# A change to a kernel

A Trainium2 kernel in Tile. Each change is traced through the code before it is run; then its result is given, and at the end why.

## The inputs

From the reference program:

~~~python
D_MODEL = 1024
BATCH = 1
SEQ = 512
DEPTH = 1
N_MEM = 256
N_BRANCH = 4
W_BRANCH = D_MODEL // 2
POOL_WINDOWS = (2, 4, 8, 16)
POOL_GROUP = W_BRANCH // len(POOL_WINDOWS)
DIL_GROUPS = ((128, 1), (512, 4), (2048, 16))
ATT_HEADS = 8
ATT_HEAD_DIM = W_BRANCH // ATT_HEADS
SSM_GROUP = 16
SSM_GROUPS = W_BRANCH // SSM_GROUP
SSM_STATE = 64
SGU_CHUNK = 128
SGU_GROUPS = 4
SGU_GROUP_DIM = W_BRANCH // SGU_GROUPS
X_HEADS = 4
X_HEAD_DIM = 128
D_FF = 4 * D_MODEL
REL_BUCKETS = 32
REL_MAX_DIST = 2048
EPS = 1e-6
NEG_INF = -1e30
N_ATT_COLS = 3 * len(DIL_GROUPS) * W_BRANCH
OFF_POOL = 0
OFF_ATT = OFF_POOL + W_BRANCH
OFF_SSM = OFF_ATT + N_ATT_COLS
OFF_SGU = OFF_SSM + W_BRANCH
OFF_GATE = OFF_SGU + 2 * W_BRANCH
IN_WIDTH = OFF_GATE + N_BRANCH * D_MODEL
kernel_name = 'hybrid_gated_parallel_mixer_block'
~~~

The reference program's inputs, by name, type and shape:

~~~text
x: float32 [1, 512, 1024]
mem: float32 [1, 256, 1024]
rel_bias: float32 [32, 24]
g_mix_pre: float32 [1, 1024]
g_mix_post: float32 [1, 1024]
w_in: float32 [1, 1024, 10752]
gate_b: float32 [1, 4, 1024]
pool_w: float32 [1, 4, 128, 128]
pool_scale: float32 [1, 512]
a_re: float32 [1, 32, 64]
a_im: float32 [1, 32, 64]
log_dt: float32 [1, 32]
b_re: float32 [1, 32, 64, 16]
b_im: float32 [1, 32, 64, 16]
c_re: float32 [1, 32, 16, 64]
c_im: float32 [1, 32, 16, 64]
d_skip: float32 [1, 512]
w_glu: float32 [1, 512, 512]
b_glu: float32 [1, 512]
sgu_ln_g: float32 [1, 512]
sgu_ln_b: float32 [1, 512]
w_s: float32 [1, 4, 128, 128]
b_s: float32 [1, 4, 128]
w_up: float32 [1, 4, 512, 1024]
w_out: float32 [1, 1024, 1024]
g_x_pre: float32 [1, 1024]
g_x_post: float32 [1, 1024]
g_mem: float32 [1, 1024]
w_cq: float32 [1, 1024, 512]
w_ckv: float32 [1, 1024, 1024]
w_co: float32 [1, 512, 1024]
g_ff_pre: float32 [1, 1024]
g_ff_post: float32 [1, 1024]
w_ff1: float32 [1, 1024, 4096]
w_ff2: float32 [1, 4096, 1024]
~~~

## The kernel

This version passes the check below. Parts that the changes do not touch are left out, as marked.

~~~python
from contextlib import ExitStack
import numpy as np
import concourse.bass as bass
import concourse.tile as tile
from concourse import mybir
from concourse._compat import with_exitstack
F32 = mybir.dt.float32
F32R = mybir.dt.float32r
AF = mybir.ActivationFunctionType
ALU = mybir.AluOpType
P = 128
T = 512
D = 1024
EPS = 1e-6
NEG = -1e30
HEADS = 8
NPAIR = 4
NST = 16
NPRE = 5
DILS = (1, 4, 16)
BANDS = (128, 128, 32)
OFF_POOL = 0
OFF_Q = 512
OFF_K = OFF_Q + 1536
OFF_V = OFF_K + 1536
OFF_SSM = 5120
OFF_SGU = OFF_SSM + 512
OFF_GATE = OFF_SGU + 1024
V_GMIX, V_GMEM, V_GATEB, V_POOLS, V_DSK, V_BGLU, V_ARE, V_AIM, V_LDT = 0, 8, 16, 48, 52, 56, 60, 76, 92
NV = 108
R_MIXPOST, R_XPRE, R_XPOST, R_FFPRE, R_FFPOST, R_LN, R_BS = range(7)
C_ID, C_TRI, C_CNT, C_SEL = 0, 128, 256, 320
NC_ = 320 + 512
INV2PI = float(np.float32(1.0 / (2.0 * np.pi)))
MAGIC = float(np.float32(1.5 * 2.0 ** 23))
PI2_1 = 6.28125
PI2_2 = float(np.round((2.0 * np.pi - 6.28125) * 2.0 ** 19) / 2.0 ** 19)
PI2_3 = float(np.float32(2.0 * np.pi - PI2_1 - PI2_2))
PI_LIM = float(np.float32(3.1415925))
HALF_PI = float(np.float32(np.pi / 2))
def chunk_order():
    o = [("L", "w_in", OFF_SSM), ("L", "w_in", OFF_SSM + 128), ("L", "w_in", OFF_POOL + 384), ("L", "w_in", OFF_POOL + 256)]
    o += [("L", "w_in", OFF_POOL + 128), ("L", "w_in", OFF_POOL)]
    o += [("R", "w_in", k, OFF_SGU + 512) for k in range(4)]
    o += [("L", "w_in", OFF_SGU + 128 * c) for c in range(4)]
    def gates(b):
        r = []
        for cp in range(4):
            r += [("L", "w_in", OFF_GATE + b * D + 128 * c) for c in (2 * cp, 2 * cp + 1)]
            r += [("U", "w_up", b, cp)]
        return r
    o += gates(0)
    o += [("L", "w_in", OFF_SSM + 256), ("L", "w_in", OFF_SSM + 384)]
    o += gates(3)
    for g in range(3):
        o += [("R", "w_in", k, OFF_V + 512 * g) for k in range(4)]
    for hp in range(NPAIR):
        for g in range(3):
            o += [("L", "w_in", OFF_Q + 512 * g + 128 * hp), ("L", "w_in", OFF_K + 512 * g + 128 * hp)]
    o += [("U", "w_glu", 0, cp) for cp in range(2)]
    o += gates(2)
    o += gates(1)
    early = [("P", "w_ff1", 128 * c) for c in range(NPRE)]
    for h in range(2):
        for k in range(4):
            o += [("R", "w_out", k, 512 * h)]
            if (h, k) in ((0, 1), (0, 2), (0, 3)):
                o += [early.pop(0)]
    o += [("L", "w_ckv", 128 * c) for c in range(4)]
    for k in range(4):
        o += [("R", "w_ckv", k, 512)]
        if k in (1, 3):
            o += [early.pop(0)]
    o += [("L", "w_cq", 128 * c) for c in range(4)]
    o += [("R", "w_co", k, 512 * h) for k in range(2) for h in range(2)]
    o += [("L", "w_ff1", 128 * c) for c in range(NPRE, 32)]
    o += [("R", "w_ff2", k, 512 * h) for h in range(2) for k in range(16)]
    return o
def host_chunk(w, d):
    if d[0] in "LP":
        return w[:, d[2]:d[2] + 128].reshape(8, 128, 128).transpose(1, 0, 2)
    if d[0] == "U":
        return w[d[2]][:, d[3] * 256:d[3] * 256 + 256].reshape(4, 128, 2, 128).transpose(1, 2, 0, 3)
    return w[d[2] * 256:d[2] * 256 + 256, d[3]:d[3] + 512].reshape(2, 128, 512).transpose(1, 0, 2)
@with_exitstack
def body(ctx: ExitStack, tc: tile.TileContext, xT, xn, memT, wch, vec, rows, cst, biasT, poolw, wsT, bst, cbd, out):
    nc = tc.nc
    ctx.enter_context(tc.manual_schedule())
    order = chunk_order()
    NGEN = 56
    WB = 5
    RB = 3
    LA = 3
    PER = 6
    NWARM = 12
    con = ctx.enter_context(tc.tile_pool(name="con", bufs=1))
    wraw = ctx.enter_context(tc.tile_pool(name="wraw", bufs=RB))
    whl = ctx.enter_context(tc.tile_pool(name="whl", bufs=WB))
    hp_ = ctx.enter_context(tc.tile_pool(name="hp", bufs=1))
    gen = ctx.enter_context(tc.tile_pool(name="gen", bufs=NGEN))
    sm = ctx.enter_context(tc.tile_pool(name="sm", bufs=24))
    ps = ctx.enter_context(tc.tile_pool(name="ps", bufs=8, space=bass.MemoryType.PSUM))
    act, dve, pool, pe, sp = nc.scalar, nc.vector, nc.gpsimd, nc.tensor, nc.sync
    def G(name, dt=F32, shape=None):
        return gen.tile(shape or [P, 512], dt, name=name, tag="g")
    def S(name, n=16, dt=F32):
        return sm.tile([P, n], dt, name=name, tag="s")
    def bank(name):
        return ps.tile([P, 512], F32, name=name, tag="b")
    def f32(a):
        return a.bitcast(F32)
    def acopy(o, i, scale=1.0):
        act.activation(out=o, in_=i, func=AF.Copy, scale=scale)
    def lo_of(lo, hi, src, scale=1.0):
        if isinstance(scale, float) and scale == 1.0:
            dve.tensor_sub(out=lo, in0=src, in1=f32(hi))
        else:
            dve.scalar_tensor_tensor(out=lo, in0=src, scalar=scale, in1=f32(hi), op0=ALU.mult, op1=ALU.subtract)
    fore, back = [], []
    def tick(ahead=True):
        if ahead:
            pump()
        for q in (fore, back):
            for g in list(q):
                if next(g, "end") == "end":
                    q.remove(g)
    def later(g):
        fore.append(g)
    def now(g):
        if next(g, "end") != "end":
            fore.append(g)
    def finish(g):
        while g in fore or g in back:
            tick()
    def drain():
        while fore:
            tick()
    def split(hi, lo, src, scale=1.0):
        acopy(hi, src, scale)
        yield
        lo_of(lo, hi, src, scale)
        yield
    raws, queue, pre, at = [], [], [], [0, 0, 0, 0]
    def fetch(parts=1):
        raw = wraw.tile([P, 1024], F32, name="wr", tag="wr")
        for i in range(parts):
            c = slice(1024 * i // parts, 1024 * (i + 1) // parts)
            sp.dma_start(out=raw[:, c], in_=wch[at[0]][:, c])
        raws.append(raw)
        at[0] += 1
    def issue(parts=1):
        raw = raws.pop(0)
        if order[at[1]][0] == "P":
            pre.append([])
            for i in range(2):
                c = slice(512 * i, 512 * i + 512)
                hi, lo = G("ph", F32R), G("pl", F32R)
                acopy(hi, raw[:, c])
                dve.tensor_sub(out=lo, in0=raw[:, c], in1=f32(hi))
                pre[-1].append((hi, lo))
            at[1] += 1
            return
        hi = whl.tile([P, 1024], F32R, name="wh", tag="wh")
        lo = whl.tile([P, 1024], F32R, name="wl", tag="wl")
        for i in range(parts):
            c = slice(1024 * i // parts, 1024 * (i + 1) // parts)
            acopy(hi[:, c], raw[:, c])
            dve.tensor_sub(out=lo[:, c], in0=raw[:, c], in1=f32(hi[:, c]))
        queue.append((hi, lo))
        at[1] += 1
    def pump():
        if at[1] < len(order) and (order[at[1]][0] == "P" or len(queue) < min(LA, WB - at[3])):
            while len(raws) < 1:
                fetch()
            issue()
        while at[0] < min(len(order), at[1] + RB - 1):
            fetch()
    def chunk(*d, keep=0):
        while order[at[2]][0] == "P":
            at[2] += 1
        assert order[at[2]] == d, (order[at[2]], d)
        at[2] += 1
        at[3] = keep
        while not queue:
            pump()
        at[3] = keep + 1
        hi, lo = queue.pop(0)
        v, n = {"L": ("p (k c) -> p k c", {"k": 8}), "U": ("p (c k m) -> p c k m", {"c": 2, "k": 4}),
                "R": ("p (k c) -> p k c", {"k": 2})}[d[0]]
        return hi.rearrange(v, **n), lo.rearrange(v, **n)
    def mm3(o, lh, ll, rh, rl, start, stop):
        pe.matmul(out=o, lhsT=lh, rhs=rh, start=start, stop=False)
        pe.matmul(out=o, lhsT=lh, rhs=rl, start=False, stop=False)
        pe.matmul(out=o, lhsT=ll, rhs=rh, start=False, stop=stop)
    def proj(d, ah, al, n=T):
        wh, wl = chunk(*d)
        b = bank("pj")
        for k in range(8):
            mm3(b[:, :n], wh[:, k], wl[:, k], ah(k), al(k), k == 0, k == 7)
            if k == 3 and n == T:
                tick()
        tick()
        return b
    ct = con.tile([P, NC_], F32, name="ct")
    vt = con.tile([P, NV], F32, name="vt")
    ident = ct[:, C_ID:C_ID + 128]
    ones = con.tile([P, P], F32, name="ones")
    mhalf = con.tile([P, 16], F32, name="mhalf")
    mone = con.tile([P, 16], F32, name="mone")
    econ = con.tile([P, 16], F32, name="econ")
    rs0 = con.tile([P, 4], F32, name="rs0")
    selr = con.tile([16, 512], F32R, name="selr")
    gbh = con.tile([P, 32], F32, name="gbh")
    bgh = con.tile([P, 4], F32, name="bgh")
    hh = hp_.tile([P, 8, T], F32R, name="hh", tag="hh")
    hl = hp_.tile([P, 8, T], F32R, name="hl", tag="hl")
    def kth(t):
        return lambda k: t[:, k]
    def gx(k):
        return vt[:, V_GMIX + k:V_GMIX + k + 1]
    xk = [G("xk") for k in range(8)]
    xh = [G("xh", F32R) for k in range(8)]
    xl = [G("xl", F32R) for k in range(8)]
    sp.dma_start(out=vt, in_=vec)
    sp.dma_start(out=xk[0], in_=xT[:, 0])
    fetch(2)
    for k in range(1, 8):
        sp.dma_start(out=xk[k], in_=xT[:, k])
    for _ in range(2):
        fetch()
    sp.dma_start(out=ct, in_=cst)
    fetch()
    dve.memset(ones, 1.0)
    dve.memset(mhalf, -0.5)
    dve.memset(mone, -1.0)
    dve.memset(econ, float(np.float32(np.e)))
    acopy(rs0, ones[:, 0:4])
    wu = bank("wu")
    for _ in range(NWARM):
        pe.matmul(out=wu[:, 0:P], lhsT=ones, rhs=ones, start=True, stop=True)
    def xsplit(k):
        acopy(xh[k], xk[k], gx(k))
        lo_of(xl[k], xh[k], xk[k], gx(k))
    xsplit(0)
    issue(2)
    for k in range(1, 8):
        xsplit(k)
    issue(2)
    def rstd(o, ss, n, scale):
        v = S("var")
        dve.tensor_scalar(out=v[:, :n], in0=ss, scalar1=scale, scalar2=EPS, op0=ALU.mult, op1=ALU.add)
        pool.tensor_tensor(out=o, in0=v[:, :n], in1=mhalf[:, :n], op=ALU.pow)
    def sums(b, acc, nt):
        for i in range(nt):
            pe.matmul(out=b[:, i:i + 1], lhsT=acc[:, i * P:(i + 1) * P], rhs=ones[:, 0:1], start=True, stop=True)
    def spread(b, nt, rs):
        rstd(rs[:, :nt], b[:, :nt], nt, 1.0 / D)
        dg = G("dg")
        for i in range(nt):
            dve.tensor_scalar(out=dg[:, i * P:(i + 1) * P], in0=ident, scalar1=rs[:, i:i + 1], scalar2=None, op0=ALU.mult)
        return dg
    def spread_mm(r, dg, nt):
        for i in range(nt):
            pe.matmul(out=r[:, i * P:(i + 1) * P], lhsT=ones, rhs=dg[:, i * P:(i + 1) * P], start=True, stop=True)
    mag = con.tile([P, NST], F32, name="mag")
    Mc = con.tile([P, NST, 9], F32, name="Mc")
    Ms = con.tile([P, NST, 9], F32, name="Ms")
    Cp = [G(f"Cp{i}", F32, [P, 8, 2, 32]) for i in range(2)]
    EC = G("EC", F32, [P, NST, 32])
    ES = G("ES", F32, [P, NST, 32])
    def ts(o, a, s1, op0, s2=None, op1=None):
        if s2 is None:
            pool.tensor_scalar(out=o, in0=a, scalar1=s1, scalar2=None, op0=op0)
        else:
            pool.tensor_scalar(out=o, in0=a, scalar1=s1, scalar2=s2, op0=op0, op1=op1)
    def tt(o, a, b, op):
        pool.tensor_tensor(out=o, in0=a, in1=b, op=op)
    MUL, ADD, SUB = ALU.mult, ALU.add, ALU.subtract
    seeded = []
    def ssm_params():
        wk = G("wk", F32, [P, 32, 16])
        ids = iter(range(32))
        def N():
            return wk[:, next(ids)]
        are, aim, ldt = (vt[:, c:c + 16] for c in (V_ARE, V_AIM, V_LDT))
        lre, dt, a, th = N(), N(), N(), N()
        ts(lre, are, -1e-4, ALU.min)
        tt(dt, econ, ldt, ALU.pow)
        tt(a, lre, dt, MUL)
        tt(th, aim, dt, MUL)
        an = G("an", F32, [P, 3, 144])
        ang, kf, ab = an[:, 0], an[:, 1], an[:, 2]
        a3 = ang.rearrange("p (j l) -> p j l", l=9)
        for lv in range(9):
            ts(a3[:, :, lv], th, float(1 << lv), MUL)
        ts(kf, ang, INV2PI, MUL)
        ts(kf, kf, MAGIC, ADD)
        ts(kf, kf, -MAGIC, ADD)
        for c in (PI2_1, PI2_2, PI2_3):
            ts(ab, kf, -c, MUL)
            tt(ang, ang, ab, ADD)
        ts(ang, ang, PI_LIM, ALU.min, -PI_LIM, ALU.max)
        hs, ab0 = N(), N()
        ts(hs, a3[:, :, 0], 0.5, MUL)
        yield
        ts(ab, ang, 0.0, ALU.max, -1.0, MUL)
        ts(kf, ang, 0.0, ALU.min, HALF_PI, ADD)
        tt(ab, ab, kf, ADD)
        act.activation(out=Ms.rearrange("p j l -> p (j l)"), in_=ang, func=AF.Sin)
        act.activation(out=Mc.rearrange("p j l -> p (j l)"), in_=ab, func=AF.Sin)
        act.activation(out=hs, in_=hs, func=AF.Sin)
        yield
# ... lines 313 to 380 left out
    def ssm_u(i, b, r=None, wait=0):
        u = G("u")
        if r is None:
            acopy(u, b)
        else:
            dve.tensor_mul(out=u, in0=b, in1=r)
            yield
        for _ in range(wait):
            yield
        uh, ul = G("uh", F32R), G("ul", F32R)
        acopy(uh, u)
        yield
        dve.tensor_sub(out=ul, in0=u, in1=f32(uh))
        u_t[i] = u
        yield
        for q in range(4):
            s = G("U", F32R, [96, 512])
            sl = slice(32 * q, 32 * q + 32)
            for n, v in enumerate((uh, ul, uh)):
                sp.dma_start(out=f32(s[32 * n:32 * n + 32]), in_=f32(v[sl]))
            ust[4 * i + q] = s
        yield
    hs_ = {}
    def ssm_tile(j):
# ... lines 405 to 427 left out
        U = ust.pop(j)
# ... lines 429 to 476 left out
    def ssm():
        live, wait = [], 6
        j = 0
        while j < NST or live:
            if j < NST and wait <= 0 and j in ust and seeded:
                live.append(ssm_tile(j))
                j += 1
                wait = PER
            wait -= 1
            for g in list(live):
# ... lines 487 to 489 left out
    def branch():
        return [G(f"bh{k}", F32R) for k in range(4)], [G(f"bl{k}", F32R) for k in range(4)]
# ... lines 492 to 517 left out
    def first(i):
        wh, wl = chunk(*order[i])
        b = bank(f"f{i}")
        for k in range(8):
            mm3(b, wh[:, k], wl[:, k], xh[k], xl[k], k == 0, k == 7)
            if k == 3 and i > 0:
                tick()
        if i > 0:
            tick()
        return b
    def start():
# ... lines 529 to 549 left out
        R = G("R")
# ... lines 551 to 553 left out
        def h_(k):
            hk[k] = G("hk")
            dve.scalar_tensor_tensor(out=hk[k], in0=xk[k], scalar=gx(k), in1=R, op0=MUL, op1=MUL)
            acopy(hh[:, k], hk[k])
        def l_(k):
            lo_of(hl[:, k], hh[:, k], hk.pop(k))
        now(ssm_u(0, fb[0], R))
        h_(0)
        yield
        now(ssm_u(1, fb[1], R, 14))
        h_(1)
        l_(0)
        back.append(ssm())
        acopy(selr, ct[0:16, C_SEL:C_SEL + 512])
        yield
        for k in range(2, 9):
            if k < 8:
                h_(k)
            l_(k - 1)
            if 2 <= k < 6:
                while fb[k] is None:
                    yield
                pg.append(pool_group(5 - k, fb[k], R, k * 2))
                now(pg[-1])
            yield
    pg = []
    params = ssm_params()
    next(params)
    st_gen = start()
    fb = [None] * 6
    fb[0] = first(0)
    next(st_gen)
    sp.dma_start(out=pw, in_=poolw)
    back.append(st_gen)
    for i in range(1, 6):
        fb[i] = first(i)
    dve.tensor_scalar(out=gbh, in0=vt[:, V_GATEB:V_GATEB + 32], scalar1=0.5, scalar2=None, op0=MUL)
    dve.tensor_scalar(out=bgh, in0=vt[:, V_BGLU:V_BGLU + 4], scalar1=0.5, scalar2=None, op0=MUL)
    def row(r, n=D, off=0):
        t = [G("row") for _ in range(n // 512)]
        for i, x in enumerate(t):
            sp.dma_start(out=x, in_=rows[r, off + 512 * i:off + 512 * i + 512].partition_broadcast(P))
        return t
    ln = row(R_LN)
    bs_row = row(R_BS, 512)[0]
    wsm = G("wsm", F32, [P, 4, 128])
    sp.dma_start(out=wsm, in_=wsT)
    vf = {}
    def seg(a, i):
        return lambda k: a[:, k, P * i:P * i + P]
    def xseg(a, i):
        return lambda k: a[k][:, P * i:P * i + P]
    def stride4(a, r):
        return lambda k: a[:, k].rearrange("p (l r) -> p r l", r=4)[:, r]
    def natural(descs, cols, sink):
        banks, n = [None] * len(cols), len(descs)
        for c, d in enumerate(descs):
            wh, wl = chunk(*d)
            for i, (ah, al) in enumerate(cols):
                if c == 0:
                    banks[i] = bank("nat")
                for kk in range(2):
                    k = 2 * c + kk
                    mm3(banks[i], ah(k), al(k), wh[:, kk], wl[:, kk], k == 0, k == 2 * n - 1)
                if i % 2 == 1:
                    tick()
                if c == n - 1:
                    later(sink(i, banks[i]))
    def sgu_v(i, b):
        v = G(f"vf{i}")
        act.activation(out=v, in_=b, func=AF.Gelu_apprx_tanh, scale=rs0[:, i:i + 1])
        yield
        st, mv, rs = S("st"), S("mv"), S("rs")
        dve.bn_stats(out=st[:, :6], in_=v)
        dve.bn_aggr(out=mv[:, :2], in_=st[:, :6])
        yield
        rstd(rs[:, :1], mv[:, 1:2], 1, 1.0)
        dve.scalar_tensor_tensor(out=v, in0=v, scalar=mv[:, 0:1], in1=ln[0], op0=SUB, op1=MUL)
        yield
        dve.scalar_tensor_tensor(out=v, in0=v, scalar=rs[:, 0:1], in1=ln[1], op0=MUL, op1=ADD)
        vf[i] = v
        yield
    natural([("R", "w_in", k, OFF_SGU + 512) for k in range(4)], [(xseg(xh, i), xseg(xl, i)) for i in range(4)], sgu_v)
    finish(st_gen)
    tri = ct[:, C_TRI:C_TRI + 128]
    dve.tensor_mul(out=wsm, in0=wsm, in1=tri.unsqueeze(1).to_broadcast([P, 4, 128]))
    da = branch()
    def sgu_u(c, b):
        ug = G("ug")
        act.activation(out=ug, in_=b, func=AF.Gelu_apprx_tanh)
        yield
        while len(vf) < 4:
            yield
        for _ in range(8 + 3 * c):
            yield
        sv = bank("sv")
        for i in range(4):
            pe.matmul(out=sv[:, P * i:P * i + P], lhsT=vf[i][:, P * c:P * c + P], rhs=wsm[:, c], start=True, stop=True)
        yield
        t = G("svt")
        dve.tensor_add(out=t.rearrange("p (n t) -> p n t", n=4), in0=sv.rearrange("p (n t) -> p n t", n=4),
                       in1=bs_row[:, P * c:P * c + P].unsqueeze(1).to_broadcast([P, 4, P]))
        yield
        dve.tensor_mul(out=t, in0=t, in1=ug)
        yield
        yield from split(da[0][c], da[1][c], t)
    for c in range(4):
        later(sgu_u(c, proj(("L", "w_in", OFF_SGU + 128 * c), kth(hh), kth(hl))))
    merged = {}
    def gates(bi, br, last=None):
        bh, bl = br
        for cp in range(4):
            gt = {}
            def gate(c, b):
                gt[c] = G("gt")
                act.activation(out=gt[c], in_=b, func=AF.Tanh, scale=0.5, bias=gbh[:, 8 * bi + c:8 * bi + c + 1])
                yield
            def up(c, b, gt):
                if c not in merged:
                    merged[c] = G(f"mg{c}")
                    dve.scalar_tensor_tensor(out=merged[c], in0=gt[c], scalar=1.0, in1=b, op0=ADD, op1=MUL)
                    yield
                    return
                dve.scalar_tensor_tensor(out=gt[c], in0=gt[c], scalar=1.0, in1=b, op0=ADD, op1=MUL)
                yield
                dve.tensor_add(out=merged[c], in0=merged[c], in1=gt[c])
                yield
                if last:
                    yield from last(c)
            for c in (2 * cp, 2 * cp + 1):
                later(gate(c, proj(("L", "w_in", OFF_GATE + bi * D + 128 * c), kth(hh), kth(hl))))
            wh, wl = chunk("U", "w_up", bi, cp)
            for cc in range(2):
                b = bank("up")
                for k in range(4):
                    mm3(b, wh[:, cc, k], wl[:, cc, k], bh[k], bl[k], k == 0, k == 3)
                tick()
                later(up(2 * cp + cc, b, gt))
    for g in pg + [params]:
        finish(g)
    gates(0, pa)
    for i in (2, 3):
        later(ssm_u(i, proj(("L", "w_in", OFF_SSM + 128 * i), kth(hh), kth(hl))))
    gates(3, da)
    V = {}
    for g in range(3):
        def sink(i, b, g=g):
            t = G(f"V{g}{i}")
            V[g, i] = t
            acopy(t, b)
            yield
        natural([("R", "w_in", k, OFF_V + 512 * g) for k in range(4)],
                [(seg(hh, i), seg(hl, i)) if g == 0 else (stride4(hh, i), stride4(hl, i)) for i in range(4)], sink)
    att, stats, sums_ = {}, [], {}
    def attention(hp, q, k, bias):
        if hp % 2 == 0:
            stats.append((S("stA", 32), S("stB", 32)))
        stA, stB = stats[hp // 2]
        units = [(h, i) for i in range(4) for h in range(2)]
        Lt, Pt, PTb, PTt = {}, {}, {}, {}
        o_ = {}
        def qk(i):
            lo = 0 if i else 128
            s = slice(P * i, P * i + P)
            for h in range(2):
                Lt[2 * i + h] = bank("L")
            for g in range(3):
                for h in range(2):
                    e = slice(64 * h, 64 * h + 64)
                    L = Lt[2 * i + h]
                    if g == 0:
                        ks = slice(P * (i - 1) + lo, P * (i - 1) + lo + 256)
                        for n, (a, b) in enumerate(((0, 0), (0, 1), (1, 0))):
                            pe.matmul(out=L[:, lo:lo + 256], lhsT=q[0][a][e, s], rhs=k[0][b][e, ks], start=n == 0, stop=n == 2)
                    else:
                        pe.matmul(out=L[:, 128 + 128 * g:256 + 128 * g], lhsT=q[g][e, s], rhs=k[g][e, s], start=True, stop=True)
        def parts(u):
            h, i = units[u]
            for st, sl in ((stA, slice(0 if i else 128, 256)), (stB, slice(256, 512))):
                c = 8 * i + 4 * (hp % 2) + h
                yield sl, st[:, c:c + 1], st[:, c + 2:c + 3]
        def mx(u):
            L, Pm = Lt.pop(u), G("Pm")
            Pt[u] = Pm
            for sl, nm, _ in parts(u):
                dve.tensor_tensor_reduce(out=Pm[:, sl], in0=L[:, sl], in1=bias[units[u][0]][:, sl], scale=-1.0, scalar=1e38,
                                         op0=ADD, op1=ALU.min, accum_out=nm)
        def ex(u):
            Pm = Pt[u]
            for sl, nm, s in parts(u):
                act.activation(out=Pm[:, sl], in_=Pm[:, sl], func=AF.Exp, scale=-1.0, bias=nm, accum_out=s)
        def tr(u):
            Pm = Pt.pop(u)
            b = PTb[u] = bank("PT")
            for s in range(0 if units[u][1] else 128, 512, 128):
                pe.transpose(out=b[:, s:s + 128], in_=Pm[:, s:s + 128], identity=ident)
        def ev(u):
            lo = 0 if units[u][1] else 128
            b, o = PTb.pop(u), G("PTs")
            PTt[u] = o
            if u % 2:
                dve.tensor_copy(out=o[:, lo:], in_=b[:, lo:])
            else:
                acopy(o[:, lo:], b[:, lo:])
        def pv(i):
            if i == 0:
                o_["A"], o_["B"] = bank("oA"), bank("oB")
            o = [PTt.pop(2 * i + h) for h in range(2)]
            s = slice(P * i, P * i + P)
            for n, (O, v) in enumerate((("A", (0, i - 1)), ("A", (0, i)), ("B", (1, i)), ("B", (2, i)))):
                if n == 0 and i == 0:
                    continue
                for h in range(2):
                    e = slice(64 * h, 64 * h + 64)
                    cs = slice(128 * hp + 64 * h, 128 * hp + 64 * h + 64)
                    pe.matmul(out=o_[O][e, s], lhsT=V[v][:, cs], rhs=o[h][:, 128 * n:128 * n + 128],
                              start=n == 0 or n == 2 or (n == 1 and i == 0), stop=n % 2 == 1)
        for t in range(8 + 5):
            if t >= 6 and t % 2 == 0:
                pv((t - 6) // 2)
            for n, step in ((4, ev), (3, tr), (2, ex), (1, mx)):
                if 0 <= t - n < 8:
                    step(t - n)
            if t < 8 and t % 2 == 0:
                qk(t // 2)
            yield
        oAs, oBs = G("oAs"), G("oBs")
        acopy(oAs, o_["A"])
        acopy(oBs.rearrange("c (p r) -> c r p", r=4), o_["B"].rearrange("c (r p) -> c r p", r=4))
        sums_[hp] = oAs, oBs
        if hp % 2:
            yield from join(hp - 1, stA, stB)
    def join(hp, stA, stB):
        x1 = bank("x1")
        for r in range(4):
            pe.transpose(out=x1[0:8, P * r:P * r + P], in_=stB[:, 8 * r:8 * r + 8], identity=ident)
        yield
        rb = G("rb", F32, [8, 512])
        acopy(rb.rearrange("c (p r) -> c r p", r=4), x1[0:8].rearrange("c (r p) -> c r p", r=4))
        yield
        x2 = bank("x2")
        for i in range(4):
            pe.transpose(out=x2[:, 8 * i:8 * i + 8], in_=rb[:, P * i:P * i + P], identity=ident[0:8, 0:8])
        yield
        Bs = S("Bs", 32)
        acopy(Bs, x2[:, 0:32])
        A = stA.rearrange("p (n k c) -> p n k c", k=2, c=2)
        B = Bs.rearrange("p (n k c) -> p n k c", k=2, c=2)
        nM, e, z, w = S("nM"), S("ee", 32), S("zz", 32), G("ww", F32R, [P, 64])
        nM = nM.rearrange("p (n c) -> p n c", c=2)
        e4 = e.rearrange("p (n g c) -> p n g c", g=2, c=2)
        z3 = z.rearrange("p (g n c) -> p g n c", g=2, c=2)
        tt(nM, A[:, :, 0], B[:, :, 0], SUB)
        ts(nM, nM, 0.0, ALU.min)
        tt(nM, nM, B[:, :, 0], ADD)
        tt(e4[:, :, 0], nM, A[:, :, 0], SUB)
        tt(e4[:, :, 1], nM, B[:, :, 0], SUB)
        yield
        act.activation(out=e, in_=e, func=AF.Exp)
        tt(z3[:, 0], e4[:, :, 0], A[:, :, 1], MUL)
        tt(z3[:, 1], e4[:, :, 1], B[:, :, 1], MUL)
        tt(z3[:, 0], z3[:, 0], z3[:, 1], ADD)
        tt(z[:, 0:16], z[:, 0:16], mone, ALU.pow)
        tt(e4[:, :, 0], e4[:, :, 0], z3[:, 0], MUL)
        tt(e4[:, :, 1], e4[:, :, 1], z3[:, 0], MUL)
        yield
        yield
        yield
        w4 = w.rearrange("p (i s c) -> p i s c", s=2, c=8)
        e3 = e.rearrange("p (i c) -> p i c", c=8)
        acopy(w4[:, :, 0], e3)
        yield
        lo_of(w4[:, :, 1], w4[:, :, 0], e3)
        yield
        yield
        x3 = bank("x3")
        for i in range(4):
            pe.transpose(out=x3[0:16, P * i:P * i + P], in_=f32(w[:, 16 * i:16 * i + 16]), identity=ident)
        yield
        wr = G("wr", F32R, [16, 512])
        acopy(wr, x3[0:16])
        yield
        for n in range(2):
            oAs, oBs = sums_.pop(hp + n)
            rA, rB = bank("rA"), bank("rB")
            pe.matmul(out=rA, lhsT=selr[:, 256 * n:256 * n + 128], rhs=wr, start=True, stop=True)
            pe.matmul(out=rB, lhsT=selr[:, 256 * n + 128:256 * n + 256], rhs=wr, start=True, stop=True)
            yield
            dve.tensor_mul(out=oAs, in0=oAs, in1=rA)
            dve.tensor_mul(out=oBs, in0=oBs, in1=rB)
            yield
            dve.tensor_add(out=oAs, in0=oAs, in1=oBs)
            att[hp + n] = oAs
            yield
    def qk_in(o, n, b, g, sc):
        if g == 0:
            o[n] = G("qh", F32R), G("ql", F32R)
            yield from split(*o[n], b, sc)
            return
        t = G("qk")
        o[n] = t
        acopy(t.rearrange("c (r p) -> c p r", r=4), b.rearrange("c (p r) -> c p r", r=4), sc)
        yield
    for hp in range(NPAIR):
        q, k = {}, {}
        for g in range(3):
            for o, off, sc in ((q, OFF_Q, 0.125), (k, OFF_K, 1.0)):
                later(qk_in(o, g, proj(("L", "w_in", off + 512 * g + 128 * hp), kth(hh), kth(hl)), g, sc))
        def run(hp=hp, q=q, k=k):
            bias = []
            for h in range(2):
                t = G("bias")
                sp.dma_start(out=t, in_=biasT[2 * hp + h])
                bias.append(t)
            yield
            yield
            yield from attention(hp, q, k, bias)
        back.append(run())
    while len(gy) < 4:
        tick()
    ga = branch()
    for i in range(4):
        later(split(ga[0][i], ga[1][i], gy[i]))
    tick()
    tick()
    ca = branch()
    def glu(c, b):
        t = G("gl")
        act.activation(out=t, in_=b, func=AF.Tanh, scale=0.5, bias=bgh[:, c:c + 1])
        yield
        dve.scalar_tensor_tensor(out=t, in0=t, scalar=1.0, in1=gy[c], op0=ADD, op1=MUL)
        yield
        yield from split(ca[0][c], ca[1][c], t, 0.5)
    for cp in range(2):
        wh, wl = chunk("U", "w_glu", 0, cp)
        for cc in range(2):
            b = bank("glu")
            for k in range(4):
                mm3(b, wh[:, cc, k], wl[:, cc, k], ga[0][k], ga[1][k], k == 0, k == 3)
            tick()
            later(glu(2 * cp + cc, b))
    gates(2, ca)
    while back:
        tick()
    ba = branch()
    for i in range(4):
        later(split(ba[0][i], ba[1][i], att[i]))
    tick()
    tick()
    mh = [G(f"mh{k}", F32R, [P, 2, 256]) for k in range(4)]
    ml = [G(f"ml{k}", F32R, [P, 2, 256]) for k in range(4)]
    def memk(t):
        return lambda k: t[k // 2][:, k % 2]
    def memseg(t, i):
        return lambda k: t[k // 2][:, k % 2, P * i:P * i + P]
    def mem_norm():
        mk = []
        for kp in range(4):
            t = G("mk", F32, [P, 2, 256])
            sp.dma_start(out=t, in_=memT[:, 2 * kp:2 * kp + 2])
            mk.append(t)
        yield
        sqs = []
        for kp in range(4):
            sq = G("msq", F32, [P, 2, 256])
            act.activation(out=sq, in_=mk[kp], func=AF.Square)
            sqs.append(sq)
            if kp % 2:
                yield
        for kp in range(1, 4):
            dve.tensor_add(out=sqs[0], in0=sqs[0], in1=sqs[kp])
            yield
        dve.tensor_add(out=sqs[0][:, 0], in0=sqs[0][:, 0], in1=sqs[0][:, 1])
        yield
        yield
        sb = bank("ssq")
        sums(sb, sqs[0][:, 0], 2)
        yield
        dg = spread(sb, 2, S("rs"))
        yield
        yield
        r = bank("rb")
        spread_mm(r, dg, 2)
        yield
        R = G("R")
        acopy(R[:, :256], r[:, :256])
        yield
        for k in range(8):
            m = mk[k // 2][:, k % 2]
            dve.scalar_tensor_tensor(out=m, in0=m, scalar=vt[:, V_GMEM + k:V_GMEM + k + 1], in1=R[:, :256], op0=MUL, op1=MUL)
            if k % 2:
                yield
                acopy(mh[k // 2], mk[k // 2])
                yield
                lo_of(ml[k // 2], mh[k // 2], mk[k // 2])
        yield
    mem_gen = mem_norm()
    back.append(mem_gen)
    mgh = [G(f"mgh{c}", F32R) for c in range(8)]
    mgl = [G(f"mgl{c}", F32R) for c in range(8)]
    gates(1, ba, lambda c: split(mgh[c], mgl[c], merged[c], 0.5))
    x_t = {}
    for i in range(4):
        for h in range(2):
            t = G(f"x{i}{h}")
            sp.dma_start(out=t, in_=xn[:, i, 512 * h:512 * h + 512])
            x_t[i, h] = t
    yg, ssd = {}, {}
    def rstd2(rs, s):
        tt(s[:, 2:3], s[:, 0:1], s[:, 1:2], ADD)
        ts(s[:, 2:3], s[:, 2:3], 1.0 / D, MUL, EPS, ADD)
        tt(rs[:, 0:1], s[:, 2:3], mhalf[:, 0:1], ALU.pow)
    def half0(i, b, g_post):
        ssd[i] = S("ss")
        yg[i] = G("yg")
        sq = G("sqj")
        act.activation(out=sq, in_=b, func=AF.Square, accum_out=ssd[i][:, 0:1])
        dve.tensor_mul(out=yg[i], in0=b, in1=g_post[0])
        yield
    def norm1(i, b, g_post):
        s, rs = ssd[i], S("rs")
        sq = G("sqj")
        act.activation(out=sq, in_=b, func=AF.Square, accum_out=s[:, 1:2])
        y1 = G("yg1")
        dve.tensor_mul(out=y1, in0=b, in1=g_post[1])
        rstd2(rs, s)
        yield
        for h, y in enumerate((yg.pop(i), y1)):
            dve.scalar_tensor_tensor(out=x_t[i, h], in0=y, scalar=rs[:, 0:1], in1=x_t[i, h], op0=MUL, op1=ADD)
    def next_h(i, b, g_post, g_pre, th, tl, slack):
        yield from norm1(i, b, g_post)
        yield
        ss, rs = S("ss"), S("rs")
        for h in range(2):
            sq = G("sqj")
            act.activation(out=sq, in_=x_t[i, h], func=AF.Square, accum_out=ss[:, h:h + 1])
        rstd2(rs, ss)
        yield
        hn = []
        for h in range(2):
            t = G("hn")
            dve.scalar_tensor_tensor(out=t, in0=x_t[i, h], scalar=rs[:, 0:1], in1=g_pre[h], op0=MUL, op1=MUL)
            hn.append(t)
        for _ in range(slack):
            yield
        bs = []
        for h in range(2):
            b = bank("ht")
            for k in range(4):
                pe.transpose(out=b[:, P * k:P * k + P], in_=hn[h][:, P * k:P * k + P], identity=ident)
            bs.append(b.rearrange("p (k t) -> p k t", k=4))
        yield
        sl = [(slice(None), slice(4 * h, 4 * h + 4), slice(P * i, P * i + P)) for h in range(2)]
        for h in range(2):
            acopy(th[sl[h]], bs[h])
        for h in range(2):
            dve.tensor_sub(out=tl[sl[h]], in0=bs[h], in1=f32(th[sl[h]]))
        yield
    h2h = hp_.tile([P, 8, T], F32R, name="h2h", tag="hh")
    h2l = hp_.tile([P, 8, T], F32R, name="h2l", tag="hl")
    gpost, gpre = row(R_MIXPOST), row(R_XPRE)
    def lk(t, i):
        return lambda k: t[k][:, P * i:P * i + P]
    natural([("R", "w_out", k, 0) for k in range(4)], [(lk(mgh, i), lk(mgl, i)) for i in range(4)], lambda i, b: half0(i, b, gpost))
    ng, nb = [], [None] * 4
    def out_mm(i, c, w):
        if c == 0:
            nb[i] = bank("nat")
        for kk in range(2):
            k = 2 * c + kk
            mm3(nb[i], lk(mgh, i)(k), lk(mgl, i)(k), w[0][:, kk], w[1][:, kk], k == 0, k == 7)
    for c in range(2):
        w = chunk("R", "w_out", c, 512)
        for i in range(4):
            out_mm(i, c, w)
            if i % 2:
                tick()
    held = [chunk("R", "w_out", 2 + c, 512, keep=c) for c in range(2)]
    for i in range(4):
        for c in range(2):
            out_mm(i, 2 + c, held[c])
        tick()
        ng.append(next_h(i, nb[i], gpost, gpre, h2h, h2l, 2))
        now(ng[i])
    kT = [G(f"kT{c}", F32R, [P, 2, 256]) for c in range(4)]
    def kT_in(c, b):
        yield from split(kT[c][:, 0], kT[c][:, 1], b[:, :256])
# ... lines 1041 to 1044 left out
    def vm_in(i, b):
        vm[i] = G(f"vh{i}", F32R), G(f"vl{i}", F32R)
        yield from split(*vm[i], b)
# ... lines 1048 to 1050 left out
    def cross(c, s, b):
# ... lines 1052 to 1057 left out
        L = bank("cL")
# ... lines 1059 to 1096 left out
    for cp in range(2):
        held = [chunk("L", "w_cq", 256 * cp + 128 * c, keep=c) for c in range(2)]
        for s in range(2):
            finish(ng[2 * s])
            finish(ng[2 * s + 1])
            for cc in range(2):
                c = 2 * cp + cc
                wh, wl = held[cc]
                b = bank("pj")
                hs = slice(256 * s, 256 * s + 256)
                for k in range(8):
                    mm3(b[:, 0:256], wh[:, k], wl[:, k], h2h[:, k, hs], h2l[:, k, hs], k == 0, k == 7)
                tick()
                cg[c, s] = cross(c, s, b)
                later(cg[c, s])
    h3h = hp_.tile([P, 8, T], F32R, name="h3h", tag="hh")
    h3l = hp_.tile([P, 8, T], F32R, name="h3l", tag="hl")
    gpost, gpre = row(R_XPOST), row(R_FFPRE)
    ng = []
    held = []
    for s in range(2):
        bb = {}
        for kp in range(2):
# ... lines 1120 to 1123 left out
            for i in (2 * s, 2 * s + 1):
                for h in range(2):
                    if kp == 0:
                        bb[i, h] = bank("nat")
                    wh, wl = held[2 * kp + h]
                    for kk in range(2):
                        k = 2 * kp + kk
                        mm3(bb[i, h], lk(och, i)(k), lk(ocl, i)(k), wh[:, kk], wl[:, kk], k == 0, k == 3)
                    tick(h == 1)
                if kp:
# ... lines 1134 to 1136 left out
    NF = 4
    f, fsp = {}, {}
    def ff_in(c, b):
        r, t = G("fr"), G(f"f{c}")
        act.activation(out=r, in_=b, func=AF.Relu)
        yield
        dve.tensor_mul(out=t, in0=r, in1=b)
        yield
        if c < NF:
            fsp[c] = G(f"fh{c}", F32R), G(f"fl{c}", F32R)
            yield from split(*fsp[c], t)
        else:
            f[c] = t
    hb = [bank("pj") for c in range(NPRE)]
    for s in (slice(0, 256), slice(256, 512)):
        for i in range(s.start // P, s.stop // P):
            finish(ng[i])
        for c in range(NPRE):
            for k in range(8):
                wh, wl = (w[:, P * (k % 4):P * (k % 4) + P] for w in pre[c][k // 4])
                mm3(hb[c][:, s], wh, wl, h3h[:, k, s], h3l[:, k, s], k == 0, k == 7)
                if k % 4 == 3:
                    tick(k == 7)
# ... lines 1160 to 1164 left out
    fh = hp_.tile([P, 8, T], F32R, name="fh", tag="hh")
    fl = hp_.tile([P, 8, T], F32R, name="fl", tag="hl")
    drain()
    done_ = [0]
    def ring(upto):
        while done_[0] < min(64, 2 * upto):
            k = done_[0]
            if k % 32 >= NF:
                acopy(fh[:, k % 8], f[k % 32])
                lo_of(fl[:, k % 8], fh[:, k % 8], f[k % 32])
            done_[0] += 1
    def fk(n, k, i):
        t = fsp[k][n] if k < NF else (fh, fl)[n][:, k % 8]
        return t[:, P * i:P * i + P]
    ring(4)
    for h in range(2):
        banks = [bank("nat") for i in range(4)]
        for c in range(16 if h == 0 else 12):
            wh, wl = chunk("R", "w_ff2", c, 512 * h)
            ring(16 * h + c + 4)
            for i in range(4):
                for kk in range(2):
                    k = 2 * c + kk
                    mm3(banks[i], fk(0, k, i), fk(1, k, i), wh[:, kk], wl[:, kk], k == 0, k == 31)
                if i % 2:
                    tick()
                if h == 0 and c == 15:
                    later(half0(i, banks[i], gpost))
    held = [chunk("R", "w_ff2", 12 + c, 512, keep=c) for c in range(4)]
    for i in range(4):
        for c in range(4):
            if i == 0:
                ring(28 + c + 2)
            wh, wl = held[c]
            for kk in range(2):
                k = 24 + 2 * c + kk
                mm3(banks[i], fk(0, k, i), fk(1, k, i), wh[:, kk], wl[:, kk], False, k == 31)
        for _ in norm1(i, banks[i], gpost):
            pass
        for h in range(2):
            sp.dma_start(out=out[i * P:(i + 1) * P, 512 * h:512 * h + 512], in_=x_t[i, h])
def _buckets(n):
    exact = 16
    nf = np.maximum(n, 1).astype(np.float32)
    large = exact + (np.log(nf / exact) / np.log(2048 / exact) * (32 - exact)).astype(np.int32)
    large = np.minimum(large, 31)
    return np.where(n < exact, n, large).astype(np.int32)
def _host(a):
# ... lines 1213 to 1215 left out
    w = {"w_in": g["w_in"][0], "w_up": g["w_up"][0], "w_glu": g["w_glu"], "w_out": g["w_out"][0], "w_cq": g["w_cq"][0],
         "w_ckv": g["w_ckv"][0], "w_co": g["w_co"][0], "w_ff1": g["w_ff1"][0], "w_ff2": g["w_ff2"][0]}
    order = chunk_order()
    wch = np.empty((len(order), P, 1024), f32)
    for i, d in enumerate(order):
        wch[i] = host_chunk(w[d[1]], d).reshape(P, 1024)
    def cols(v):
        return v.reshape(-1, P).T
# ... lines 1224 to 1269 left out
def kernel(**inputs):
# ... lines 1271 to 1275 left out
    for k, v in arrays.items():
        feed["in_" + k] = v
        args[k] = nc.dram_tensor("in_" + k, v.shape, F32, kind="ExternalInput").ap()
    out = nc.dram_tensor("out_0_dram", (T, D), F32, kind="ExternalOutput").ap()
    with tile.TileContext(nc) as tc:
        body(tc, *args.values(), out)
    r = run_bass_kernel_spmd(nc, [feed], core_ids=[0])
    return r.results[0]["out_0_dram"].reshape(1, T, D)
~~~

## The check

Each version is built for the chip and then run in the instruction-level simulator with its race detector on. The run must end, and the outputs must be finite and agree with the reference within bounds. A version can fail by a data race, a semaphore race, a deadlock, NaN or inf, wrong values, a read of memory that it has not written, or a refusal by the build. The simulator fills memory that was never written with NaN and refuses most reads of bytes that still belong to an earlier tile. Tile gives a tile its slot at its first write; tiles of one tag take their slots in the order in which the code first writes them, while other ready work may be reordered; a deadlock over slots is found when the kernel is built. The race detector takes semaphore waits and drains, with what follows from them, as order. Queue order serves between TensorE's matmuls and transposes, except in the row-tile case below; on another engine it does not order a compute instruction's write after an earlier compute instruction's read, whatever the distance. It also counts as data races, when nothing orders them, two engines on one PSUM bank and 32-partition quadrant, reads included; two matmuls from different row tiles of one tiling mode into one bank and quadrant; and two Pool instructions in which different Q7 cores both read or both write the same 16 partitions, the cores being counted from each operand's start partition. A wait on an engine's compute instruction covers its earlier compute instructions. Most reads of SBUF or PSUM bytes last written under another tensor's name are refused, padding included.

## Change 1, to the kernel above

~~~diff
--- before.py
+++ after.py
@@ -87,15 +87,16 @@
     nc = tc.nc
     ctx.enter_context(tc.manual_schedule())
     order = chunk_order()
-    NGEN = 56
-    WB = 5
+    NGEN = 48
+    NBIG = 14
+    WB = [NBIG // 2]
     RB = 3
     LA = 3
-    PER = 6
+    PER = 7
     NWARM = 12
     con = ctx.enter_context(tc.tile_pool(name="con", bufs=1))
     wraw = ctx.enter_context(tc.tile_pool(name="wraw", bufs=RB))
-    whl = ctx.enter_context(tc.tile_pool(name="whl", bufs=WB))
+    whl = ctx.enter_context(tc.tile_pool(name="whl", bufs=NBIG))
     hp_ = ctx.enter_context(tc.tile_pool(name="hp", bufs=1))
     gen = ctx.enter_context(tc.tile_pool(name="gen", bufs=NGEN))
     sm = ctx.enter_context(tc.tile_pool(name="sm", bufs=24))
@@ -160,8 +161,8 @@
                 pre[-1].append((hi, lo))
             at[1] += 1
             return
-        hi = whl.tile([P, 1024], F32R, name="wh", tag="wh")
-        lo = whl.tile([P, 1024], F32R, name="wl", tag="wl")
+        hi = whl.tile([P, 1024], F32R, name="wh", tag="w")
+        lo = whl.tile([P, 1024], F32R, name="wl", tag="w")
         for i in range(parts):
             c = slice(1024 * i // parts, 1024 * (i + 1) // parts)
             acopy(hi[:, c], raw[:, c])
@@ -169,7 +170,7 @@
         queue.append((hi, lo))
         at[1] += 1
     def pump():
-        if at[1] < len(order) and (order[at[1]][0] == "P" or len(queue) < min(LA, WB - at[3])):
+        if at[1] < len(order) and (order[at[1]][0] == "P" or len(queue) < min(LA, WB[0] - at[3])):
             while len(raws) < 1:
                 fetch()
             issue()
@@ -695,12 +696,14 @@
     for i in (2, 3):
         later(ssm_u(i, proj(("L", "w_in", OFF_SSM + 128 * i), kth(hh), kth(hl))))
     gates(3, da)
+    WB[0] = NBIG // 2 - 3
     V = {}
     for g in range(3):
         def sink(i, b, g=g):
-            t = G(f"V{g}{i}")
-            V[g, i] = t
-            acopy(t, b)
+            if i % 2 == 0:
+                t = whl.tile([P, 1024], F32, name=f"V{g}{i}", tag="w")
+                V[g, i], V[g, i + 1] = t[:, 0:512], t[:, 512:1024]
+            acopy(V[g, i], b)
             yield
         natural([("R", "w_in", k, OFF_V + 512 * g) for k in range(4)],
                 [(seg(hh, i), seg(hl, i)) if g == 0 else (stride4(hh, i), stride4(hl, i)) for i in range(4)], sink)
@@ -895,6 +898,7 @@
     gates(2, ca)
     while back:
         tick()
+    WB[0] = NBIG // 2
     ba = branch()
     for i in range(4):
         later(split(ba[0][i], ba[1][i], att[i]))
~~~

### Trace

1. The diff, hunk by hunk.
 - Constants: `NGEN` 56 to 48 (tag "g", 2 KiB slots), `WB` 5 becomes the list `[7]`, `whl` gets `bufs=14`, `PER` 6 to 7 (spacing of `ssm_tile` starts).
 - `issue`: `wh` and `wl` share tag "w".
 - `pump`: reads `WB[0]`.
 - After `gates(3, da)`: `WB[0] = 4`. V moves from twelve "g" tiles to six [P,1024] F32 tiles under tag "w", written in halves by `sink`.
 - After `while back: tick()`: `WB[0] = 7`.

2. Space. Before, `whl` held 2 tags x 5 x 4096 = 40960 bytes and `gen` 56 x 2048 = 114688, together 155648 per partition. After: 14 x 4096 = 57344 and 48 x 2048 = 98304, together 155648. The sum is equal, so the build has the room it had.

3. Does tag "w" overfill? The pump condition is `len(queue) < min(LA, WB[0] - at[3])`. In a `natural`, `at[3]` is 1, so the queue reaches min(3, 3) = 3 pairs. With the pair in use that is 4 pairs, 8 tiles. V adds 2 per g: 2, 4, 6. The peak is 8 + 6 = 14 of 14 slots. Before the limit drops, min(3, 6) = 3 also gives 4 pairs, so nothing is left over. Tag "w" holds.

4. Is `V[g, i + 1]` set before the odd sink uses it? In the last trip c = 3: i = 0 queues sink0. At i = 1 `tick()` runs sink0, which makes the tile and both views, then sink1 is queued. i = 2 queues sink2. At i = 3 `tick()` runs sink1 and then sink2, and sink3 is queued and runs at a later tick. `fore` is walked in order, so the view exists each time. Each half is written by its own `acopy` before `pv` reads `V[v][:, cs]`, with cs at most 512. The operand stays F32 in SBUF with unit step, legal as a stationary operand.

5. Restoring 7. `while back: tick()` emits every `pv` first, so the V tiles' last reads precede. Held groups of four pairs (`w_ff2`, keep 3) give `at[3]` = 4 and a queue of min(3, 3) = 3, so 7 pairs = 14 tiles. That closes at exactly the limit.

6. Tag "g" now has 48 slots in every phase, while V's twelve leave it only in the V and attention phases. Which later phases had used the slots 49 to 56? First the feed-forward: f 28, `fsp` 8, `x_t` 8, post-norm row 2 (its load is in lines left out) make 46, plus one `fr`: 47. At h = 0, c = 15, `ring(20)` has passed k = 39, so f4 to f7 are freed: 24 + 8 + 8 + 2 = 42, with four `yg` and a `sqj` 47. This phase fits.

7. The w_out phase. List the "g" tiles written before the first `half0` that still have a later reader:
 - `mgh` 8 and `mgl` 8: read by `natural` for half 0 and again by `out_mm` for half 1. 16.
 - `x_t`: 4 x 2 = 8, read in `norm1`. 24.
 - `gpost, gpre = row(R_MIXPOST), row(R_XPRE)`: 2 + 2, both read in `next_h`. 28.
 - `mh` 4 and `ml` 4, each [P,2,256] = 2 KiB: read by the w_ckv chunks, which come after w_out in `chunk_order`. 36.
 
 Are `mh` and `ml` written by then? `mem_norm` has about 22 yields; `gates(1, ...)` gives 4 x (2 x 2 + 2) = 24 ticks and the first `natural` two per chunk. They are written.

8. The early w_ff1 chunks. `chunk_order` places one "P" after each of w_out (0,1), (0,2), (0,3). `issue` for "P" makes two `ph` and two `pl`, and appends them to `pre`, read only in the `hb` loop of the feed-forward. Each P is 4 slots and `pump` issues it whatever the queue length. P1 and P2 precede R(3, half 0), so they are certainly out before c = 3 runs. P3 follows R(3); with three pairs of lookahead `at[1]` passes it by about c = 1. Three P chunks give 12. 36 + 12 = 48.

9. Now c = 3, i = 1: `tick()` runs `half0(0, ...)`. Its first line that writes is `act.activation(out=sq, ..., accum_out=...)`, and `sq = G("sqj")` is tile 49 against 48 slots. `yg[0]` would follow it. By the fourth `half0` the demand is 48 + 4 `yg` + 1 = 53. Under the old 56 this fits, in agreement with that version passing. Even if P3 were counted out, 44 + 4 + 1 = 49 still exceeds 48.

10. Can any of the 48 be freed without this activation finishing? The last of `mgh`/`mgl`, k = 6 and 7, need half 1's last matmuls with chunk R(3, half 1). At this tick the queue holds R(0), R(1), R(2) of half 1, the three allowed; R(3)'s `acopy(hi...)` comes later on ScalarE, whose order `tc.manual_schedule()` keeps as written, so it sits behind the blocked `sqj` write. `mh`/`ml` need w_ckv weights, later still. `x_t`, `gpost[1]`, `gpre` are read by `norm1`/`next_h` after half 1's banks. `pre` waits for the feed-forward. None of these holders can release first; the `mgh`/`mgl` of k = 0 to 3, whose last matmuls need only R(0) and R(1) of half 1, may.

11. Could dead tiles have been miscounted? `merged` (8), `ba` (8), `gt`, `mk` and `sqs` are left out of the 48, so the count is a lower bound. Each counted tile but `mh` and `ml` has a printed reader later in the code. Reordering of ready work gives no later tag "g" tile a slot first, since tag "g" tiles take slots in first-write order and the `sqj` write precedes later ones.

12. Other places. `PER` = 7 only spaces the starts; the body of `ssm_tile` is left out, so its peak cannot be formed. Attention loses 12 V tiles and 8 slots, so it has four more than before. The early phase (xk, xh, xl 24, Cp/EC/ES 4, and more) has unseen parts and may be tight, but would fail the same way. No new unordered access or new PSUM use was found.

13. Weighing. Tag "w" is exact and V is sound. The likely fault is the slot count of tag "g": at least 48 live tiles when `half0` of the w_out phase needs another. The forecast is a slot deadlock found when the kernel is built.

Verdict before the run: it deadlocks (chance of passing: 7 in 100).

### Result

The version deadlocked.

~~~text
DeadlockException: Deadlock detected!
Tile gt_2144 (needed by I-2145, InstActivation from kernel.py::670) is waiting for a slot of tag 'g' of pool 'gen' (bufs=48); all of that tag's slots are held by Cp0_182, Cp1_183, EC_184, ES_185, U_1868, U_1872, U_1876, U_1880, U_1929, U_1933, U_1937, U_1941, a_1635, a_1823, a_2022, bh0_809, bh1_810, bh2_811, bh3_812, bl0_813, bl1_814, bl2_815, bl3_816, braw_2115, c_1637, c_1825, c_2024, d_2025, gt_2092, gy0_1772, mg0_1277, mg1_1308, mg2_1430, mg3_1465, mg4_1587, mg5_1612, mg6_1732, mg7_1770, t1_2121, tC_1743, tC_1954, tC_2117, tS_1744, tS_1955, tS_2118, u_1818, u_1884, u_461.
Tile wr_2237 (needed by I-2238, InstDMACopy from kernel.py::149) is waiting for a slot of tag 'wr' (without tag= or offset=, a tile's tag is its name) of pool 'wraw' (bufs=3); all of that tag's slots are held by wr_2090, wr_2142, wr_2190.
Tile up_2297 (needed by I-2298, InstMatmult from kernel.py::193) is waiting for a slot of tag 'b' of pool 'ps' (bufs=8); all of that tag's slots are held by bi_2167, br_2166, pj_2073, pj_2173, pj_2220, up_2125, up_2150, up_2261.
If the tiles on a line above must be live at the same time, raise bufs= for their tag or give some of them another tag.
  line 1284, in kernel: with tile.TileContext(nc) as tc:
~~~

## Trying a fix

The message stops in `gates(3, da)`, before the w_out phase of steps 7 to 9: `gt_2144` needs a 49th "g" slot. Recounted, the 48 held are `mg0` to `mg7` 8, the `bh`/`bl` of `da` 8, `U` 8, `Cp`/`EC`/`ES` 4, `u` 3, `gy0` 1, `gt_2092` 1, and 15 `a`, `c`, `d`, `braw`, `t1`, `tC`, `tS`, likely of `ssm_tile`. `NGEN = 48` sets it off; V's twelve slots are not yet in use here, and `PER = 7` keeps waiting `U` tiles longer. A repair must supply the slots for this phase and for step 9's 53. Ten "w" slots hold six V tiles and two weight pairs, so `NBIG = 10` pays for `NGEN = 56`. `PER = 6` restores the `ssm_tile` spacing with which 56 sufficed.

~~~diff
--- before.py
+++ after.py
@@ -88,10 +88,10 @@
     ctx.enter_context(tc.manual_schedule())
     order = chunk_order()
-    NGEN = 48
-    NBIG = 14
+    NGEN = 56
+    NBIG = 10
     WB = [NBIG // 2]
     RB = 3
     LA = 3
-    PER = 7
+    PER = 6
     NWARM = 12
     con = ctx.enter_context(tc.tile_pool(name="con", bufs=1))
~~~

Outside V, the "g" and PSUM demand is again that of the passing version, with V's twelve tiles gone from "g". Space is 56 x 2048 + 10 x 4096 = 155648, as before. The new risk is tag "w": with `WB[0]` at 2, one pair in use and one queued make 4, plus six V tiles, exactly 10. No group with `keep` falls in that span, and five pairs are back for the groups of four. The count closes without slack. Chance of passing: 93 in 100.

The patched version passed the check.

The run confirms that the patch cures the fault for the check; the patched version was not run on a chip. "step 9's 53" is false: by that count the need is 52, since `sqj` ends before `yg[3]` is written. `PER = 6` was not tested alone, so its need is unproven, and its effect on `U` rests on left-out lines. The patch gives up the smaller `gen`, the new spacing and, in the V span and while the four `w_co` chunks are held, two queued weight pairs.

## Why change 1 failed

The deciding rule, from the message, is that a tile waits until a slot of its tag is free. Moving tiles to another tag lowers the demand only while those tiles are live. The move begins with the V `natural`s, after the phase that stopped; until then the old 56 slots protected these lines. Most SSM holders are written in left-out lines, so the whole chain is not shown.

On a chip. The build stops while the instructions are being ordered, so no program exists and nothing reaches a chip.

The trace in hindsight. The forecast was right: pool, tag and deadlock at the build are correct, but the phase is not the reported one. Steps 7 to 10 decided it on w_out, and step 6 asked only "Which later phases had used the slots", passing over `gates(3, da)`; step 12 left `ssm_tile` uncounted.

Step 9: "By the fourth `half0` the demand is 48 + 4 `yg` + 1 = 53" is false. `sqj` is last used by its own activation, before `yg[3]` is written, so by that count the need is 52, which the 56 slots of the patched version cover. The fallback "44 + 4 + 1 = 49 still exceeds 48" is false for the same reason: without P3 the need by that count is 44 + 3 + 1 = 48, which fits, so the forecast for this phase rests on P3 being out, as step 8 counts it, and on no `mgh`/`mgl` being released first, which step 10 does not show. At 48 that second deadlock was not run.

Step 6: "at h = 0, c = 15, `ring(20)` has passed k = 39" is false. The call is `ring(19)`, up to k = 37, freeing f4 and f5.

Step 5: for `w_ff2`, "a queue of min(3, 3) = 3, so 7 pairs = 14 tiles" is false. Those four held chunks are the last in `chunk_order`, so the queue behind them is empty and they take 4 pairs, 8 tiles; tag "w" still fits there.

The 155648-byte total stands.

To carry over. When a pool is shrunk because some tiles move to another tag, count the live tiles in every phase in which those tiles are not live, before their first write and after their last use, since the move frees nothing there. Here these include the gates that run beside the SSM, and later the w_out phase. Count a scratch tile only up to its last access.
